# A change to a kernel

A Trainium2 kernel in Tile. Each change is traced through the code before it is run; then its result is given, and at the end why.

## The inputs

From the reference program:

~~~python
D_MODEL = 1024
BATCH = 1
SEQ = 256
DEPTH = 1
HEAD_DIM = 64
RMS_EPS = 1e-6
NEG_INF = -1e30
ATTN_SCALE = HEAD_DIM ** -0.5
POOL_WIDTH = 512
POOL_GROUPS = 4
POOL_GROUP_DIM = POOL_WIDTH // POOL_GROUPS
POOL_WINDOWS = (2, 4, 8, 16)
SWA_Q_HEADS = 8
SWA_KV_HEADS = 2
SWA_GROUP = SWA_Q_HEADS // SWA_KV_HEADS
SWA_WINDOW = 128
SWA_BLOCK = 128
SWA_WIDTH = SWA_Q_HEADS * HEAD_DIM
SWA_KV_WIDTH = SWA_KV_HEADS * HEAD_DIM
MOBA_HEADS = 8
MOBA_BLOCK = 256
MOBA_TOPK = 3
MOBA_Q_CHUNK = 64
MOBA_WIDTH = MOBA_HEADS * HEAD_DIM
N_BRANCH = 3
IN_SIZES = (POOL_WIDTH, POOL_WIDTH,
            SWA_WIDTH, SWA_KV_WIDTH, SWA_KV_WIDTH, SWA_WIDTH,
            MOBA_WIDTH, MOBA_WIDTH, MOBA_WIDTH, MOBA_WIDTH,
            N_BRANCH * D_MODEL)
IN_WIDTH = sum(IN_SIZES)
DEPTH_2 = 2
CHUNK = 64
LEFT_CHUNKS = 8
BAND_CHUNKS = LEFT_CHUNKS + 1
BAND = BAND_CHUNKS * CHUNK
MIX_WIDTH = D_MODEL
RWKV_WIDTH = MIX_WIDTH // 2
ATT_WIDTH = MIX_WIDTH - RWKV_WIDTH
DECAY_LORA = 64
def setup_inputs(seed=0):
    out = dict(first_inputs(seed))
    for name, value in second_inputs(seed + 1).items():
        if name != "x":
            out[name + "_2"] = value
    return out
def setup_inputs(seed=0):
    import zlib
    import numpy as np
    out = dict(_drawn_inputs(seed))
    spreads = {}
    factors = {'sink_logits': 8.0,
     'l0_a0_2': 3.565,
     'l0_k_k_2': 4.249,
     'l0_lnx_b_2': 6.618,
     'l1_pw1_b_2': 6.966,
     'l1_dw_b_2': 3.564,
     'l1_ln_b_2': 7.48,
     'l1_pw2_b_2': 4.721}
    for name, (base, spread) in spreads.items():
        noise = np.random.default_rng([zlib.crc32(name.encode()), seed]).standard_normal(out[name].shape)
        drawn = base * np.exp(spread * noise) if base else spread * noise
        out[name] = __import__('jax').numpy.asarray(drawn.astype(out[name].dtype))
    for name, factor in factors.items():
        out[name] = (out[name] * factor).astype(out[name].dtype)
    return out
~~~

## The kernel

This version passes the check below. Parts that the changes do not touch are left out, as marked.

~~~python
import math
from contextlib import ExitStack
import numpy as np
import concourse.bass as bass
import concourse.tile as tile
from concourse import mybir
from concourse._compat import with_exitstack
F32 = mybir.dt.float32
F32R = mybir.dt.float32r
BF16 = mybir.dt.bfloat16
AF = mybir.ActivationFunctionType
ALU = mybir.AluOpType
AX = mybir.AxisListType
P = 128
S = 256
KT = 8
NEG = -1e30
EXP_HALF = math.exp(-0.5)
IN1_BLOCKS = (
    list(range(18, 22)) + list(range(22, 26)) + list(range(26, 30)) + list(range(8, 12)) + [12, 13]
    + list(range(0, 8)) + list(range(14, 18)) + list(range(30, 34)) + list(range(34, 58))
)
IN2_BLOCKS = [4, 5, 6, 7, 12, 0, 1, 2, 3, 8, 9, 10, 11, 14, 15, 16, 17, 13] + list(range(18, 26))
NQ = 6
NWARM = 12
SWA_PERM = [0, 4, 1, 5, 2, 6, 3, 7]
PK = {}
_PK_FIELDS = [
    ("norm_g", 8), ("final_norm_g", 8), ("pool_scale", 4), ("sink", 8), ("l0_norm_mix", 8), ("mu", 14),
    ("w0", 4), ("a0", 4), ("k_k", 4), ("k_a", 4), ("r_k", 4), ("lnx_w", 4), ("lnx_b", 4),
    ("l0_norm_ffn", 8), ("l1_norm_mix", 8), ("pw1_b", 16), ("dw_b", 8), ("ln_w", 8), ("ln_b", 8),
    ("pw2_b", 8), ("l1_norm_ffn", 8), ("final_norm", 8), ("dw", 248), ("taps", 8 * 4 * NQ),
]
_o = 0
for _n, _w in _PK_FIELDS:
    PK[_n] = (_o, _w)
    _o += _w
NPK = _o
CS = {}
_CS_FIELDS = [
    ("ident", 128), ("bones", 128), ("reset", 256), ("mq", 128), ("mk", 128),
    ("mdT", 64), ("eye64", 64), ("eye16", 256), ("sel", 4), ("hs", 32), ("hb", 128), ("eye32", 32),
]
_o = 0
for _n, _w in _CS_FIELDS:
    CS[_n] = (_o, _w)
    _o += _w
NCS = _o
def _consts():
    p = np.arange(P)[:, None]
    c = np.zeros((P, NCS), np.float32)
    def put(name, value):
        o, w = CS[name]
        c[:, o:o + w] = value
    r = p % 64
    j = np.arange(64)[None, :]
    put("ident", np.eye(P))
    put("bones", p // 64 == np.arange(P)[None, :] // 64)
    put("reset", np.broadcast_to(np.arange(S)[None, :] % 64 != 0, (P, S)))
    upper = r < j
    same = r // 16 == j // 16
    put("mq", np.concatenate([-1.0 * (upper & ~same), 1.0 * (r <= j)], 1))
    put("mk", np.concatenate([1.0 * upper, 1.0 * (r <= j)], 1))
    put("mdT", 1.0 * (upper & same))
    put("eye64", r == j)
    put("eye16", np.eye(16).reshape(1, 256))
    put("eye32", np.arange(32)[None, :] == p % 32)
    put("sel", np.concatenate([p % 2 == 0, p % 2 == 1, p // 32 % 2 == 0, p // 32 % 2 == 1], 1))
    put("hs", np.arange(32)[None, :] == p // 64)
    put("hb", np.arange(P)[None, :] // 64 == p % 32)
    k = np.arange(S)[None, :]
    moba = np.where(k <= 128 + p, 0.0, NEG)
    swa = np.where((k <= 128 + p) & (k > p), 0.0, NEG)
    swa[:, 128:] = moba[:, 128:]
    inv = [np.broadcast_to(1.0 / np.minimum(np.arange(S) + 1, w), (P, S)) for w in (2, 4, 8, 16)]
    early = np.concatenate([moba, swa] + inv, 1).astype(np.float32)
    return c, early
def _blocks(w, blocks):
    k, n = w.shape
    a = w.reshape(k // P, P, n // P, P).transpose(2, 1, 0, 3)
    return a[blocks].reshape(len(blocks), P, -1)
def _chan(v):
    return v.reshape(-1, P).T
def layout(d):
    x = d["x"][0]
    out = {"xT": x.T.reshape(KT, P, S).transpose(1, 0, 2)}
    w_in = d["w_in"][0].copy()
    for base in (1024, 1792):
        w_in[:, base:base + 512] = d["w_in"][0][:, base:base + 512].reshape(1024, 8, 64)[:, SWA_PERM].reshape(1024, 512)
    w_b = d["w_proj_b"][0].reshape(8, 64, 1024)[SWA_PERM].reshape(512, 1024)
    proj = np.concatenate([_blocks(w, list(range(8))).reshape(8, P, 4, P)
                           for w in (d["w_proj_a"][0], w_b, d["w_proj_c"][0])], 2)
    proj = proj.reshape(4, 2, P, 12, P).transpose(0, 2, 1, 3, 4).reshape(4, P, 3, 1024)
    proj = proj.transpose(0, 2, 1, 3).reshape(12, P, 1024)
    wo = _blocks(d["l0_w_out_2"], list(range(8))).reshape(4, 2, P, 2, 4, P)
    wo = wo.transpose(3, 0, 2, 1, 4, 5).reshape(8, P, 1024)
    def down(w):
        a = _blocks(w, list(range(8))).reshape(8, P, 4, 1024)
        return a.transpose(0, 2, 1, 3).reshape(32, P, 1024)
    pw2 = d["l1_pw2_2"]
    tail = _blocks(pw2[512:], list(range(8))).reshape(4, 2, P, 512).transpose(0, 2, 1, 3).reshape(4, P, 1024)
    pw2 = np.concatenate([pw2[:512].reshape(4, P, 1024), tail], 0)
    glu = [b for m in range(8) for b in (m, m + 8)]
    out["wall"] = np.concatenate([
        _blocks(w_in, IN1_BLOCKS), proj, _blocks(d["w_out"][0], list(range(8))),
        _blocks(d["l0_w_in_2"], IN2_BLOCKS), wo,
        _blocks(d["l0_ffn_up_2"], list(range(32))), down(d["l0_ffn_down_2"]),
        _blocks(d["l1_pw1_2"], glu), pw2,
        _blocks(d["l1_ffn_up_2"], list(range(32))), down(d["l1_ffn_down_2"]),
    ], 0)
    pk = np.zeros((P, NPK), np.float32)
    def put(name, value):
        o, w = PK[name]
        pk[:, o:o + w] = value
    put("norm_g", _chan(d["norm_g"][0]))
    put("final_norm_g", _chan(d["final_norm_g"]))
    put("pool_scale", _chan(d["pool_scale"][0]))
    put("sink", np.broadcast_to(d["sink_logits"][0][SWA_PERM], (P, 8)))
    put("l0_norm_mix", _chan(d["l0_norm_mix_2"]))
    put("mu", _chan(d["l0_shift_mu_2"]))
    for n in ("w0", "a0", "k_k", "k_a", "r_k", "lnx_w", "lnx_b", "norm_ffn"):
        name = "l0_norm_ffn" if n == "norm_ffn" else n
        put(name, _chan(d[f"l0_{n}_2"]))
    for n in ("norm_mix", "pw1_b", "dw_b", "ln_w", "ln_b", "pw2_b", "norm_ffn"):
        name = f"l1_{n}" if n.startswith("norm") else n
        put(name, _chan(d[f"l1_{n}_2"]))
    put("final_norm", _chan(d["final_norm_2"]))
    put("dw", d["l1_dw_2"].T.reshape(KT, P, 31).transpose(1, 0, 2).reshape(P, 248))
    t = d["l1_dw_2"][:4 * NQ].reshape(NQ, 4, KT, 4, 32)
    put("taps", t.transpose(1, 4, 2, 0, 3).reshape(P, -1))
    out["pk"] = pk
    out["cst"], out["early"] = _consts()
    out["lora"] = np.concatenate([np.concatenate([d["l0_w2_2"], d["l0_a2_2"]], 0), d["l0_g2_2"]], 1)
    out["poolw"] = d["pool_w"][0].transpose(1, 0, 2).reshape(P, 512)
    rb = d["l0_rel_bias_2"][:, ::-1]
    rb = np.concatenate([np.repeat(rb[:, :1], 127, 1), rb, np.repeat(rb[:, -1:], 128, 1)], 1)
    out["rel"] = np.stack([rb[:, 127 - p:127 - p + S] for p in range(P)])
    return {k: np.ascontiguousarray(v) for k, v in out.items()}
IN_NAMES = ["xT", "wall", "pk", "cst", "early", "poolw", "lora", "rel"]
NUNITS = 264
DEPTH = 3
RAW = 2
class Weights:
    def __init__(self, nc, wall, raw, hl):
        self.nc, self.wall, self.raw, self.hl = nc, wall, raw, hl
        self.rawt = {}
        self.ready = {}
        self.loaded = 0
        self.n = 0
    def load(self, g):
        nc = self.nc
        while self.loaded <= min(g, NUNITS // RAW - 1):
            i = self.loaded
            t = self.raw.tile([P, RAW, 1024], F32, tag="raw", name=f"raw{i}")
            src = self.wall[i * RAW:(i + 1) * RAW].rearrange("g p f -> p g f")
            if i == 0:
                nc.sync.dma_start(t[:, 0, 0:512], src[:, 0, 0:512])
                nc.sync.dma_start(t[:, 0, 512:1024], src[:, 0, 512:1024])
                nc.sync.dma_start(t[:, 1], src[:, 1])
            elif i < 3:
                nc.sync.dma_start(t[:, 0], src[:, 0])
                nc.sync.dma_start(t[:, 1], src[:, 1])
            else:
                nc.sync.dma_start(t, src)
            self.rawt[i] = t
            self.loaded += 1
    def upto(self, u):
        nc = self.nc
        while self.n <= min(u, NUNITS - 1):
            n = self.n
            g, j = divmod(n, RAW)
            self.load(g)
            src = self.rawt[g][:, j, :]
            hi = self.hl.tile([P, 1024], F32R, tag="wh", name=f"wh{n}")
            lo = self.hl.tile([P, 1024], F32R, tag="wl", name=f"wl{n}")
            for a, b in ([(0, 512), (512, 1024)] if n < 2 else [(0, 1024)]):
                nc.scalar.activation(hi[:, a:b], src[:, a:b], AF.Copy)
                nc.vector.tensor_tensor(lo[:, a:b], src[:, a:b], hi.bitcast(F32)[:, a:b], op=ALU.subtract)
            self.ready[n] = (hi, lo)
            self.n += 1
    def get(self, u, ahead=DEPTH):
        self.upto(u + ahead)
        return self.ready.pop(u)
def drain(*gens):
    live = list(gens)
    while live:
        for g in list(live):
            if next(g, "end") == "end":
                live.remove(g)
@with_exitstack
def network(ctx: ExitStack, tc, xT, wall, pk, cst, early, poolw, lora, rel, out):
    nc = tc.nc
    V, A, G, T = nc.vector, nc.scalar, nc.gpsimd, nc.tensor
    keep = ctx.enter_context(tc.tile_pool(name="keep", bufs=1))
    rawp = ctx.enter_context(tc.tile_pool(name="rawp", bufs=3))
    hlp = ctx.enter_context(tc.tile_pool(name="hlp", bufs=DEPTH + 1))
    act = ctx.enter_context(tc.tile_pool(name="act", bufs=1))
    psm = ctx.enter_context(tc.tile_pool(name="psm", bufs=1, space=bass.MemoryType.PSUM))
    uid = [0]
    def nm(s):
        uid[0] += 1
        return f"{s}{uid[0]}"
    def s4(name, dt=F32):
        return act.tile([P, 4, S], dt, tag="s4", bufs=26, name=nm(name))
    def s1w(name):
        return act.tile([P, 288], F32, tag="s1", bufs=18, name=nm(name))
    def s1(name):
        return s1w(name)[:, :S]
    PS = {"mm": 3, "at": 3, "aux": 2}
    def psum(tag, name):
        return psm.tile([P, 512], F32, tag=tag, bufs=PS[tag], name=nm(name))
    def mmps(name):
        return psum("mm", name)[:, :S]
    pkt = keep.tile([P, NPK], F32, name="pkt")
    cs = keep.tile([P, NCS], F32, name="cs")
    xr = keep.tile([P, KT, S], F32, name="xr")
    eps = keep.tile([P, 4], F32, name="eps")
    ones = keep.tile([P, P], F32, name="ones")
    warm2 = keep.tile([P, 1], F32, name="warm2")
    V.memset(eps[:, 0:1], 1e-6)
    V.memset(eps[:, 1:2], 1e-5)
    V.memset(eps[:, 2:3], 64e-5)
    V.memset(eps[:, 3:4], 1e-12)
    W = Weights(nc, wall, rawp, hlp)
    A.activation(warm2, eps[:, 0:1], AF.Sqrt)
    warm = act.tile([P, 512], BF16, tag="s1", bufs=18, name="warm")
    V.memset(warm, 0.0)
    V.memset(ones, 1.0)
    nc.scalar.dma_start(pkt[:, 0:KT], pk[:, 0:KT])
    nc.sync.dma_start(xr[:, 0:2], xT[:, 0:2])
    nc.scalar.dma_start(xr[:, 2:4], xT[:, 2:4])
    W.load(0)
    nc.scalar.dma_start(xr[:, 4:8], xT[:, 4:8])
    W.load(1)
    nc.sync.dma_start(pkt[:, KT:], pk[:, KT:])
    W.load(2)
    nc.sync.dma_start(cs, cst)
    wps = psum("aux", "warm")
    for i in range(NWARM):
        T.matmul(wps, warm[:, :P], warm, start=True, stop=True)
    def par(name, i):
        o, _ = PK[name]
        return pkt[:, o + i:o + i + 1]
    def parw(name):
        o, w = PK[name]
        return pkt[:, o:o + w]
    def con(name):
        o, w = CS[name]
        return cs[:, o:o + w]
    ident = con("ident")
    def mm(ps, l, r, start, stop, **kw):
        T.matmul(ps, l, r, start=start, stop=stop, **kw)
    def split(h, l, src, gain=None):
        if gain is None:
            A.activation(h, src, AF.Copy)
            V.tensor_tensor(l, src, h.bitcast(F32), op=ALU.subtract)
        else:
            A.activation(h, src, AF.Copy, scale=gain)
            V.scalar_tensor_tensor(l, src, gain, h.bitcast(F32), op0=ALU.mult, op1=ALU.subtract)
    class Pair:
        def __init__(self, name, n=KT):
            self.h = [s4(name + "h", F32R) for _ in range(n // 4)]
            self.l = [s4(name + "l", F32R) for _ in range(n // 4)]
        def at(self, k):
            return self.h[k // 4][:, k % 4, :], self.l[k // 4][:, k % 4, :]
        def put(self, k, src, gain=None):
            h, l = self.at(k)
            split(h, l, src, gain)
    def tiles(ps, w, off, pair, kts, first, last, **kw):
        hi, lo = w
        for i, kt in enumerate(kts):
            wh = hi[:, (off + i) * P:(off + i + 1) * P]
            wl = lo[:, (off + i) * P:(off + i + 1) * P]
            xh, xl = pair.at(kt)
            st = first and i == 0
            sp = last and i == len(kts) - 1
            mm(ps, wh, xh, st, False, **kw)
            mm(ps, wh, xl, False, False, **kw)
            mm(ps, wl, xh, False, sp, **kw)
    class Norm:
        def __init__(self, eng=None):
            self.acc = None
            self.eng = eng or V
        def add(self, src, gain=None):
            g = 1.0 if gain is None else gain
            if self.acc is None:
                self.acc = s1("acc")
                A.activation(self.acc, src, AF.Square, scale=g)
            else:
                sq = s1("sq")
                A.activation(sq, src, AF.Square, scale=g)
                self.eng.tensor_tensor(self.acc, self.acc, sq, op=ALU.add)
        def total(self):
            ps = psum("aux", "ss")[:, :S]
            mm(ps, ones, self.acc, True, True)
            return ps
    last_sd = [None]
    def rsq(src, scale, epsi, name):
        sd = s1("sd")
        last_sd[0] = A.activation(sd, src, AF.Sqrt, scale=scale, bias=eps[:, epsi:epsi + 1]).ins
        R = s1(name)
        V.reciprocal(R, sd)
        return R
    def rsq_wide(parts, scale, epsi):
        ss = psum("aux", "ss")[:, 0:2]
        for b in range(2):
            for i, src in enumerate(parts):
                mm(ss[:, b:b + 1], src[:, b * P:(b + 1) * P], ones[:, 0:1], b == 0 and i == 0, i == len(parts) - 1,
                   skip_group_check=True)
        st = act.tile([P, 8], F32, tag="st", bufs=6, name=nm("st"))
        last_sd[0] = A.activation(st[:, 0:2], ss, AF.Sqrt, scale=scale, bias=eps[:, epsi:epsi + 1]).ins
        V.reciprocal(st[:, 2:4], st[:, 0:2])
        R = psum("aux", "R")[:, :S]
        for b in range(2):
            mm(R[:, b * P:(b + 1) * P], st[:, 2 + b:3 + b].to_broadcast([P, P]), ident, b == 0, True, skip_group_check=True)
        return R
    unit = [0]
    def nextw(ahead=DEPTH):
        unit[0] += 1
        return W.get(unit[0] - 1, ahead)
    def lin_steps(pair, done):
        ps = mmps("lin")
        w = nextw()
        for k in range(8):
            tiles(ps, (w[0][:, k * P:], w[1][:, k * P:]), 0, pair, [k], k == 0, k == 7)
            if k == 7:
                done(ps)
            yield
    def lin8(pair, tag="mm", ahead=DEPTH):
        ps = psum(tag, "lin")[:, :S]
        tiles(ps, nextw(ahead), 0, pair, range(8), True, True)
        return ps
    def evac(dst, pair, R, tag="mm"):
        V.tensor_tensor(dst, lin8(pair, tag), R, op=ALU.mult)
    def tokens(dst, src, n):
        for b in range(2):
            ps = psum("aux", "tok")
            for i in range(n):
                T.transpose(ps[:, i * P:(i + 1) * P], src[:, i, b * P:(b + 1) * P], ident)
            A.activation(dst[:, b, :n * P], ps[:, :n * P], AF.Copy)
    last_exp = [None]
    class Head:
        def __init__(self, q, k, vt, vo, e, mask, po, sink=None, done=None):
            self.__dict__.update(q=q, k=k, vt=vt, vo=vo, e=e, mask=mask, po=po, sink=sink, done=done)
            self.rows = slice(64 * e, 64 * e + 64)
        def scores(self):
            q, k, mask, sink, rows = self.q, self.k, self.mask, self.sink, self.rows
            ps = psum("at", "sc")
            mm(ps[:, 0:256], q[rows, 128:256], k[rows, :], True, True)
            mm(ps[:, 256:384], q[rows, 0:128], k[rows, 0:128], True, True)
            sm = act.tile([P, 384], F32, tag="sm", bufs=4, name=nm("sm"))
            st = act.tile([P, 8], F32, tag="st", bufs=6, name=nm("st"))
            init = NEG if sink is None else sink
            V.tensor_tensor_reduce(sm[:, 0:256], ps[:, 0:256], mask, scale=0.125, scalar=init,
                                   op0=ALU.add, op1=ALU.max, accum_out=st[:, 0:1])
            V.tensor_tensor_reduce(sm[:, 256:384], ps[:, 256:384], mask[:, 128:256], scale=0.125, scalar=init,
                                   op0=ALU.add, op1=ALU.max, accum_out=st[:, 1:2])
            V.tensor_scalar(st[:, 2:4], st[:, 0:2], -1.0, None, op0=ALU.mult)
# ... lines 359 to 367 left out
        def flip(self):
            pt = psum("at", "pt")
            for i in range(3):
                T.transpose(pt[:, i * P:(i + 1) * P], self.sm[:, i * P:(i + 1) * P], ident)
            self.pT = act.tile([P, 384], F32, tag="pT", bufs=3, name=nm("pT"))
            A.activation(self.pT, pt[:, 0:384], AF.Copy)
        def values(self):
            vt, pT, rows = self.vt, self.pT, self.rows
            vo = slice(self.vo, self.vo + 64)
            po = self.po()
            mm(po[rows, 128:256], vt[:, 0, vo], pT[:, 0:128], True, False)
            mm(po[rows, 128:256], vt[:, 1, vo], pT[:, 128:256], False, True)
            mm(po[rows, 0:128], vt[:, 0, vo], pT[:, 256:384], True, True)
            if self.done:
                self.done(po)
    def heads(specs, lag=1):
        hs = []
        n = len(specs)
        for i in range(n + lag + 1):
# ... lines 387 to 392 left out
            if i < n:
                hs.append(specs[i]())
                hs[i].scores()
                yield
    def pairs(q, k, vt, dst, kslot, vslot, mask, sink=None, lag=1, tag="at"):
        specs = []
        for pr in range(4):
            box = []
            def po(box=box):
                if not box:
                    box.append(psum(tag, "po"))
                return box[0]
            for e in range(2):
                def done(p, pr=pr):
                    A.activation(dst[:, pr, :], p[:, :S], AF.Copy)
                def make(pr=pr, e=e, po=po, done=done if e else None):
                    return Head(q[:, pr, :], k[:, kslot(pr), :], vt, vslot(pr, e), e, mask(pr, e), po,
                                sink=sink(pr, e) if sink else None, done=done)
# ... lines 411 to 419 left out
    cq, ck, cv = s4("cq"), s4("ck"), s4("cv")
    with tc.manual_schedule(engines={mybir.EngineType.PE}):
        first = [lin8(x1, t, 0) for t in ("mm", "mm")]
        first.append(lin8(x1, "mm", 1))
        sq = [s4("sq"), s4("sq")]
        for i in range(2):
            A.activation(sq[i], xr[:, 4 * i:4 * i + 4], AF.Square)
        V.tensor_tensor(sq[0], sq[0], sq[1], op=ALU.add)
# ... lines 428 to 453 left out
    def step(gen):
        for _ in range(3):
            next(gen, None)
# ... lines 457 to 477 left out
        src = ax[g][:, :16 + S]
# ... lines 479 to 491 left out
    for _ in swa:
# ... lines 493 to 515 left out
    g12 = keep.tile([P, KT], F32, name="g12")
    omu = keep.tile([P, 14], F32, name="omu")
    oma = keep.tile([P, 4], F32, name="oma")
# ... lines 519 to 553 left out
    RR = rsq(nb.total(), 1.0 / 1024, 3, "RR")
    Ra = s1("Ra")
    A.activation(Ra, na.total(), AF.Sqrt, scale=1.0 / 1024, bias=eps[:, 0:1])
# ... lines 557 to 562 left out
    def shifted(dst, block, ps):
        u, d = s1("sh"), s1w("dif")
        G.memset(d[:, 0:1], 0.0)
        V.tensor_tensor(u, ps, RR, op=ALU.mult)
        A.activation(d[:, 1:S + 1], u, AF.Copy, scale=par("mu", block))
        def rest():
            V.scalar_tensor_tensor(dst, u, omu[:, block:block + 1], d[:, 0:S], op0=ALU.mult, op1=ALU.add)
        return rest
# ... lines 571 to 575 left out
        sq = s1("sq")
        A.activation(sq, rk_[:, pr, :], AF.Square, scale=par("k_k", pr))
        mm(pn[32 * pr:32 * pr + 32, :], con("hs"), sq, True, True, tile_position=(0, 32 * pr))
# ... lines 579 to 598 left out
        mm(ps, con("hb")[q, :], rn[q, :], True, True, tile_position=(32 * pr, 0))
# ... lines 600 to 602 left out
    V.tensor_tensor(sw, cum, sw, op=ALU.subtract)
    A.activation(ei, cum, AF.Exp, scale=EXP_HALF)
    A.activation(sw, sw, AF.Exp, scale=-EXP_HALF)
    A.activation(cum, cum, AF.Exp, scale=-EXP_HALF)
# ... lines 607 to 609 left out
    def ara(pr):
        return ar[pr // 2].rearrange("p (a b) s -> p a b s", a=2)[:, pr % 2]
    for pr in range(4):
        V.tensor_tensor(ara(pr)[:, 0, :], kk[:, pr, :], sw[:, pr, :], op=ALU.mult)
    V.tensor_tensor(kk, kk, ag, op=ALU.mult)
    V.tensor_tensor(kk, kk, ei, op=ALU.mult)
    for pr in range(4):
        V.tensor_tensor(ara(pr)[:, 1, :], rr_[:, pr, :], cum[:, pr, :], op=ALU.mult)
    ends = keep.tile([P, 4, 4], F32, name="ends")
    V.tensor_copy(ends, cum.rearrange("p a (n t) -> p n a t", n=4)[:, :, :, 63])
    be, ka = kk, ei
    def half(e):
        return slice(64 * e, 64 * e + 64)
    def each():
        for pr in range(4):
            for e in range(2):
                yield pr, e, half(e)
    halves = (half(0), half(1))
    def b4(m, w):
        return m[:, None, :].to_broadcast([P, 4, w])
    def v64(t):
        return t.rearrange("p (a b) -> p a b", a=4)
    eye = con("eye64")
    turn = [0]
    def sps(name):
        turn[0] += 1
        return psum(("aux", "at")[turn[0] % 2], name)
    def stage(l, r, name, tag=None):
        ps = (psum(tag, name) if tag else sps(name))[:, :S]
        for pr, e, rows in each():
            mm(ps[rows, pr * 64:pr * 64 + 64], l(rows, pr), r(rows, pr), True, True)
        return ps
    def flat(t):
        return lambda rows, pr: t[rows, pr * 64:pr * 64 + 64]
    def plain(ps, name, eng="a"):
        t = s1(name)
        if eng == "a":
            A.activation(t, ps, AF.Copy)
        else:
            V.tensor_copy(t, ps)
        return t
    def plus_eye(ps, name):
        t = s1(name)
        V.tensor_tensor(v64(t), v64(ps), b4(eye, 64), op=ALU.add)
        return t
# ... lines 655 to 657 left out
    def QB(n):
        return qbs[n // 2][:, n % 2]
    def QK(n):
        return qks[n // 2][:, n % 2]
    def turn64(dst, src, r):
        if r.start == 0:
            T.transpose(dst, src, ident[r, r])
        else:
            mm(dst, src, ident[r, r], True, True)
    def chunk_tokens(dst, src, name):
        for n2 in range(2):
            ps = psum("at", name)
            for c in range(2):
                for pr, e, r in each():
                    n = n2 * 2 + c
                    turn64(ps[r, c * S + pr * 64:c * S + pr * 64 + 64], src[r, pr, n * 64:(n + 1) * 64], r)
            A.activation(dst[:, 2 * n2:2 * n2 + 2, :], ps.rearrange("p (a b) -> p a b", a=2), AF.Copy)
# ... lines 675 to 680 left out
        V.tensor_copy(X, con("eye16"))
# ... lines 682 to 690 left out
        so, _ = CS["sel"]
# ... lines 692 to 707 left out
    def kappas():
        for n in range(4):
            tk = slice(n * 64, (n + 1) * 64)
            pk_ = psum("mm", "pk")
            for pr, e, r in each():
                mm(pk_[r, pr * P:(pr + 1) * P], ka[r, pr, tk], ara(pr)[r, :, tk], True, True)
                if pr == 1 and e == 1:
                    yield
            V.tensor_tensor(QK(n).rearrange("p a b c -> p a (b c)"), pk_.rearrange("p (a b) -> p a b", a=4),
                            b4(con("mk"), P), op=ALU.mult)
            yield
    def keys():
        for i in range(4):
            yield from lin_steps(x2, lambda ps: V.tensor_tensor(ak[:, i, :], ps, RR, op=ALU.mult))
    def fill():
        gens = [keys(), kappas()]
        for _ in range(8):
# ... lines 725 to 747 left out
    def more(n):
        for _ in range(n):
            next(filler, None)
    for pr in range(4):
        A.activation(ag[:, pr, :], ag[:, pr, :], AF.Identity, scale=par("k_a", pr), bias=oma[:, pr:pr + 1])
    V.tensor_tensor(rk_, rk_, ag, op=ALU.mult)
    with tc.manual_schedule(engines={mybir.EngineType.PE}):
# ... lines 755 to 771 left out
            V.tensor_tensor(v64(t), pbv[:, :, 0:64], b4(con("mdT"), 64), op=ALU.mult)
# ... lines 773 to 777 left out
        def on(k):
            for _ in range(k):
                next(steps, None)
        on(8)
        V.tensor_tensor(ei, rk_, ei, op=ALU.mult)
# ... lines 783 to 797 left out
    gs = act.tile([P, 48], F32, tag="gs", bufs=1, name=nm("gs"))
# ... lines 799 to 801 left out
    def output(n):
        tk = slice(n * 64, (n + 1) * 64)
        py = psum("aux", "py")[:, :S]
        for pr in range(4):
            c = slice(pr * 64, pr * 64 + 64)
            for r in halves:
                mm(py[r, c], QK(n)[r, pr, 1, :], vt[r, n, c], True, False)
            if n:
                for r in halves:
                    mm(py[r, c], ara(pr)[r, 1, tk], Ss[n][r, c], False, False)
            for r in halves:
                mm(py[r, c], QB(n)[r, pr, 1, :], us[n][r, c], False, True)
            if pr % 2 == 1:
                more(1)
        g0, g1 = gs[:, n * 4:n * 4 + 4], gs[:, 16 + n * 4:20 + n * 4]
        V.reduce_sum(g0, v64(py), axis=AX.X)
        V.tensor_scalar(g0, g0, 1.0 / 64, None, op0=ALU.mult)
        yd, ysq = s1("yd"), s1("ysq")
        V.tensor_tensor(v64(yd), v64(py), g0[:, :, None].to_broadcast([P, 4, 64]), op=ALU.subtract)
        A.activation(ysq, yd, AF.Square)
        V.reduce_sum(g1, v64(ysq), axis=AX.X)
        last_sqrt[0] = A.activation(g1, g1, AF.Sqrt, scale=1.0 / 64, bias=eps[:, 2:3]).ins
        g2 = gs[:, 32 + n * 4:36 + n * 4]
        V.reciprocal(g2, g1)
        V.tensor_tensor(v64(yd), v64(yd), g2[:, :, None].to_broadcast([P, 4, 64]), op=ALU.mult)
        yds.append(yd)
    def finish(n):
        tk = slice(n * 64, (n + 1) * 64)
        pyT = psum("aux", "pyT")[:, :S]
        for pr, e, r in each():
            turn64(pyT[r, pr * 64:pr * 64 + 64], yds[n][r, pr * 64:pr * 64 + 64], r)
        yo = s1("yo")
        V.tensor_tensor(v64(yo), v64(pyT), parw("lnx_w")[:, :, None].to_broadcast([P, 4, 64]), op=ALU.mult)
        V.tensor_tensor(v64(yo), v64(yo), bon[:, :, tk], op=ALU.add)
        V.tensor_tensor(v64(yo), v64(yo), gg[:, :, tk], op=ALU.mult)
        A.activation(yw.h[0][:, :, tk], v64(yo), AF.Copy)
        V.tensor_tensor(yw.l[0][:, :, tk], v64(yo), yw.h[0].bitcast(F32)[:, :, tk], op=ALU.subtract)
    with tc.manual_schedule(engines={mybir.EngineType.PE}):
        ee, eet, eeti, e2i, wf = ({} for _ in range(5))
        NT = s4("nT")
# ... lines 842 to 855 left out
        for n in range(4):
            A.activation(NT[:, n, :], stage(flat(wf[n]), flat(x0t[:, n, :]), "nt"), AF.Copy, scale=-1.0)
            more(2)
        Ss, us = [None], []
        for n in range(4):
            tk = slice(n * 64, (n + 1) * 64)
            ST = Ss[n]
            pz = psum("at", "pz")[:, :S]
            for pr in range(4):
                c = slice(pr * 64, pr * 64 + 64)
                for r in halves:
                    mm(pz[r, c], QK(n)[r, pr, 0, :], vt[r, n, c], True, ST is None)
                if ST is not None:
                    for r in halves:
                        mm(pz[r, c], ara(pr)[r, 0, tk], ST[r, c], False, True)
            zz = plain(pz, "zz", "v")
            more(2)
            uu = plain(stage(flat(NT[:, n, :]), flat(zz), "uu", "at"), "uu", "v")
            us.append(uu)
            more(2)
            if n < 3:
                pS = psum("at", "pS")[:, :S]
                for pr in range(4):
                    c = slice(pr * 64, pr * 64 + 64)
                    for r in halves:
                        mm(pS[r, c], kat[r, n, c], vt[r, n, c], True, False)
                    for r in halves:
                        mm(pS[r, c], bet[r, n, c], uu[r, c], False, True)
                sn = s1("sn")
                prev = pS
                if ST is not None:
                    V.tensor_tensor(sn, pS, ST, op=ALU.add)
                    prev = sn
                V.tensor_tensor(v64(sn), v64(prev), ends[:, n, :, None].to_broadcast([P, 4, 64]), op=ALU.mult)
                Ss.append(sn)
                output(n)
                if n:
# ... lines 893 to 897 left out
    finish(3)
    V.reciprocal(Ra, Ra)
    for i in range(2):
        G.tensor_scalar(relw[i], relw[i], 8.0, None, op0=ALU.mult)
        G.memset(relw[i][0:64, :, 192:256], NEG)
    avt = s4("avt").rearrange("p (b c) s -> p b (c s)", b=2)
    oa = s4("oa")
    for m in range(KT):
        V.scalar_tensor_tensor(xr[:, m, :], xr[:, m, :], par("final_norm_g", m), Ra, op0=ALU.mult, op1=ALU.mult)
    def wo_steps():
        for m in range(KT):
            ps = mmps("wo")
            if m % 2 == 0:
                w = nextw()
            for k in range(4):
                i = (m % 2) * 4 + k
                tiles(ps, (w[0][:, i * P:], w[1][:, i * P:]), 0, yw, [k], k == 0, k == 3)
                if k == 3:
                    V.tensor_tensor(xr[:, m, :], ps, xr[:, m, :], op=ALU.add)
                yield
    wos = wo_steps()
    with tc.issue_after(last_sqrt[0]), tc.manual_schedule(engines={mybir.EngineType.PE}):
        tokens(avt, av, 4)
        for i, _ in enumerate(pairs(aq, ak, avt, oa, lambda pr: pr, lambda pr, e: pr * 128 + e * 64,
                                    lambda pr, e: relw[(2 * pr + e) // 4][:, (2 * pr + e) % 4, :], lag=2, tag="aux")):
            for _ in range((0, 6, 1)[i] if i < 3 else (2, 1, 1)[i % 3]):
                next(wos, None)
        for _ in wos:
# ... lines 926 to 929 left out
    x3 = Pair("x3")
    for m in range(KT):
        ps = mmps("wo")
        if m % 2 == 0:
            w3 = nextw()
        tiles(ps, w3, (m % 2) * 4, yw, range(4, 8), True, True)
        V.tensor_tensor(xr[:, m, :], ps, xr[:, m, :], op=ALU.add)
        x3.put(m, xr[:, m, :], par("l0_norm_ffn", m))
        n3.add(xr[:, m, :])
    def ffn(pair, norm, after):
        sd = Pair("sd", 32)
        R2 = None
        for f in range(32):
            ps = lin8(pair)
            r = s1("r")
            A.activation(r, ps, AF.Relu)
            sq = s1("s")
            V.tensor_tensor(sq, r, r, op=ALU.mult)
            h, l = sd.at(f)
            A.activation(h, r, AF.Square)
            V.tensor_tensor(l, sq, h.bitcast(F32), op=ALU.subtract)
            if f == 1:
                R = rsq(norm.total(), 1.0 / 1024, 0, "Rf")
                R2 = s1("R2")
                V.tensor_tensor(R2, R, R, op=ALU.mult)
        for m in range(KT):
            ps = mmps("dn")
            for q in range(4):
                tiles(ps, nextw(), 0, sd, range(q * 8, q * 8 + 8), q == 0, q == 3)
            t = s1("t")
            V.tensor_tensor(t, ps, R2, op=ALU.mult)
            V.tensor_tensor(xr[:, m, :], xr[:, m, :], t, op=ALU.add)
            after(m)
    n4 = Norm()
    x4 = Pair("x4")
    def after0(m):
        x4.put(m, xr[:, m, :], par("l1_norm_mix", m))
        n4.add(xr[:, m, :])
    ffn(x3, n3, after0)
    pmean = psum("aux", "pmean")[:, :S]
    cvt_ = [s4("cv"), s4("cv")]
    NPE = 4 * NQ
    turns = 0
    def dwc(m, t):
        o = PK["dw"][0] + m * 31 + t
        return pkt[:, o:o + 1]
    ahead = [lin8(x4), lin8(x4)]
    R4 = rsq(n4.total(), 1.0 / 1024, 0, "R4")
    for m in range(KT):
        pa, pg = ahead
        at, gt = s1("at"), s1("gt")
        V.tensor_tensor(gt, pg, R4, op=ALU.mult)
        V.tensor_tensor(at, pa, R4, op=ALU.mult)
        A.activation(gt, gt, AF.Sigmoid, bias=par("pw1_b", 8 + m))
        u = s1w("u")
        G.memset(u[:, 0:30], 0.0)
        V.scalar_tensor_tensor(u[:, 30:286], at, par("pw1_b", m), gt, op0=ALU.add, op1=ALU.mult)
        Sd = s4("S").rearrange("p a s -> p (a s)")[:, :NQ * P].rearrange("p (n c) -> p n c", c=32)
        V.tensor_tensor(Sd, con("eye32")[:, None, :].to_broadcast([P, 4 * NQ, 32]),
                        parw("taps")[:, m * 4 * NQ:(m + 1) * 4 * NQ, None].to_broadcast([P, 4 * NQ, 32]), op=ALU.mult)
        wide = S + 4 * NQ - 4
        Gs = []
        for g in range(4):
            t = s1w("G")
            Gs.append(t)
            for j in range(4):
                a, z = t[32 * j:32 * j + 32, :wide], u[32 * g:32 * g + 32, j:j + wide]
                turns += 1
                if turns % 8 == 0 or m == KT - 1 and turns % 2 == 0:
                    V.tensor_copy(a, z)
                else:
                    A.activation(a, z, AF.Copy)
        if m < KT - 1:
            ahead = [lin8(x4, "mm"), lin8(x4, "mm")]
        pc = psum("at", "pc")[:, :S]
        c0 = cvt_[m // 4][:, m % 4, :]
        for q in range(NQ):
            for g in range(4):
                r = slice(32 * g, 32 * g + 32)
                mm(pc[r, :], Sd[:, 4 * q + g, :], Gs[g][:, 4 * q:4 * q + S], q == 0, q == NQ - 1,
                   tile_position=(0, 32 * g))
        V.tensor_scalar(c0, u[:, NPE:NPE + S], dwc(m, NPE), par("dw_b", m), op0=ALU.mult, op1=ALU.add)
        for i in range(NPE + 1, 31):
            V.scalar_tensor_tensor(c0, u[:, i:i + S], dwc(m, i), c0, op0=ALU.mult, op1=ALU.add)
        V.tensor_tensor(c0, c0, pc, op=ALU.add)
        mm(pmean, ones, c0, m == 0, m == KT - 1)
    mean = s1("mean")
    A.activation(mean, pmean, AF.Copy, scale=1.0 / 1024)
    sqs = [s4("sq"), s4("sq")]
    for i in range(4):
        c2 = cvt_[i // 2][:, 2 * (i % 2):2 * (i % 2) + 2, :]
        s2 = sqs[i // 2][:, 2 * (i % 2):2 * (i % 2) + 2, :]
        V.tensor_tensor(c2, c2, mean[:, None, :].to_broadcast([P, 2, S]), op=ALU.subtract)
        A.activation(s2, c2, AF.Square)
    for i in range(2):
        V.tensor_tensor(sqs[i][:, 0:2, :], sqs[i][:, 0:2, :], sqs[i][:, 2:4, :], op=ALU.add)
    V.tensor_tensor(sqs[0][:, 0:2, :], sqs[0][:, 0:2, :], sqs[1][:, 0:2, :], op=ALU.add)
    pv = psum("aux", "pv")[:, :S]
    for i in range(2):
        mm(pv, ones, sqs[0][:, i, :], i == 0, i == 1)
    RL = rsq(pv, 1.0 / 1024, 1, "RL")
    with tc.issue_after(last_sd[0]):
        A.activation(act.tile([P, 8], F32, tag="st", bufs=6, name=nm("st"))[:, 0:1], eps[:, 0:1], AF.Silu)
    cp = Pair("cp")
    for m in range(KT):
        c0 = cvt_[m // 4][:, m % 4, :]
        V.tensor_tensor(c0, c0, RL, op=ALU.mult)
        A.activation(c0, c0, AF.Silu, scale=par("ln_w", m), bias=par("ln_b", m))
        cp.put(m, c0)
    n5 = Norm()
    x5 = Pair("x5")
    banks = [psum(t, "pw2") for t in ("at", "at", "at", "mm")]
    def region(m):
        return banks[m // 2][:, (m % 2) * S:(m % 2) * S + S]
    for k in range(4):
        w = nextw()
        for m in range(KT):
            tiles(region(m), (w[0][:, m * P:(m + 1) * P], w[1][:, m * P:(m + 1) * P]), 0, cp, [k],
                  k == 0 and m % 2 == 0, False, skip_group_check=True)
    for m in range(KT):
        if m % 2 == 0:
            w3 = nextw()
        tiles(region(m), w3, (m % 2) * 4, cp, range(4, 8), False, True, skip_group_check=True)
        if m % 2 == 1:
            for j in (m - 1, m):
                V.scalar_tensor_tensor(xr[:, j, :], region(j), par("pw2_b", j), xr[:, j, :], op0=ALU.add, op1=ALU.add)
                x5.put(j, xr[:, j, :], par("l1_norm_ffn", j))
                n5.add(xr[:, j, :])
    n6 = Norm()
    ys = [s4("y") for _ in range(2)]
    squares = []
    def after1(m):
        V.tensor_scalar(ys[m // 4][:, m % 4, :], xr[:, m, :], par("final_norm", m), None, op0=ALU.mult)
        if m < KT - 1:
            n6.add(xr[:, m, :])
        else:
            squares.append(s1("sq"))
            A.activation(squares[0], xr[:, m, :], AF.Square)
    ffn(x5, n5, after1)
    R6 = rsq_wide([n6.acc] + squares, 1.0 / 1024, 0)
    for i in range(4):
        y = ys[i // 2][:, 2 * (i % 2):2 * (i % 2) + 2, :]
        V.tensor_tensor(y, y, R6[:, None, :].to_broadcast([P, 2, S]), op=ALU.mult)
        nc.sync.dma_start(out[:, 2 * i:2 * i + 2], y)
def kernel(**inputs):
    import concourse.bacc as _bacc
    import concourse.tile as _tile
    from concourse.bass_utils import run_bass_kernel_spmd as _run
    laid = layout({k: np.asarray(v) for k, v in inputs.items()})
    nc = _bacc.Bacc("TRN2", target_bir_lowering=False, num_devices=1)
    arrays, args = {}, []
    for name in IN_NAMES:
        a = laid[name]
        arrays[f"in_{name}_dram"] = a
        args.append(nc.dram_tensor(f"in_{name}_dram", a.shape, mybir.dt.from_np(a.dtype), kind="ExternalInput").ap())
    args.append(nc.dram_tensor("out_0_dram", (P, KT, S), F32, kind="ExternalOutput").ap())
    with _tile.TileContext(nc) as tc:
        network(tc, *args)
    r = _run(nc, [arrays], core_ids=[0])
    got = r.results[0]["out_0_dram"]
    return np.ascontiguousarray(got.transpose(1, 0, 2).reshape(KT * P, S).T)[None]
~~~

## The check

Each version is built for the chip and then run in the instruction-level simulator with its race detector on. The run must end, and the outputs must be finite and agree with the reference within bounds. A version can fail by a data race, a semaphore race, a deadlock, NaN or inf, wrong values, a read of memory that it has not written, or a refusal by the build. The simulator fills memory that was never written with NaN and refuses most reads of bytes that still belong to an earlier tile. Tile gives a tile its slot at its first write; tiles of one tag take their slots in the order in which the code first writes them, while other ready work may be reordered; a deadlock over slots is found when the kernel is built.

## Change 1, to the kernel above

~~~diff
--- before.py
+++ after.py
@@ -29,7 +29,7 @@
     ("norm_g", 8), ("final_norm_g", 8), ("pool_scale", 4), ("sink", 8), ("l0_norm_mix", 8), ("mu", 14),
     ("w0", 4), ("a0", 4), ("k_k", 4), ("k_a", 4), ("r_k", 4), ("lnx_w", 4), ("lnx_b", 4),
     ("l0_norm_ffn", 8), ("l1_norm_mix", 8), ("pw1_b", 16), ("dw_b", 8), ("ln_w", 8), ("ln_b", 8),
-    ("pw2_b", 8), ("l1_norm_ffn", 8), ("final_norm", 8), ("dw", 248), ("taps", 8 * 4 * NQ),
+    ("pw2_b", 8), ("l1_norm_ffn", 8), ("final_norm", 8), ("dw", 248),
 ]
 _o = 0
 for _n, _w in _PK_FIELDS:
@@ -39,7 +39,7 @@
 CS = {}
 _CS_FIELDS = [
     ("ident", 128), ("bones", 128), ("reset", 256), ("mq", 128), ("mk", 128),
-    ("mdT", 64), ("eye64", 64), ("eye16", 256), ("sel", 4), ("hs", 32), ("hb", 128), ("eye32", 32),
+    ("mdT", 64), ("eye64", 64), ("eye16", 256), ("sel", 4), ("hs", 32), ("hb", 128),
 ]
 _o = 0
 for _n, _w in _CS_FIELDS:
@@ -64,7 +64,6 @@
     put("mdT", 1.0 * (upper & same))
     put("eye64", r == j)
     put("eye16", np.eye(16).reshape(1, 256))
-    put("eye32", np.arange(32)[None, :] == p % 32)
     put("sel", np.concatenate([p % 2 == 0, p % 2 == 1, p // 32 % 2 == 0, p // 32 % 2 == 1], 1))
     put("hs", np.arange(32)[None, :] == p // 64)
     put("hb", np.arange(P)[None, :] // 64 == p % 32)
@@ -127,7 +126,10 @@
     put("final_norm", _chan(d["final_norm_2"]))
     put("dw", d["l1_dw_2"].T.reshape(KT, P, 31).transpose(1, 0, 2).reshape(P, 248))
     t = d["l1_dw_2"][:4 * NQ].reshape(NQ, 4, KT, 4, 32)
-    put("taps", t.transpose(1, 4, 2, 0, 3).reshape(P, -1))
+    diag = np.zeros((4, 32, KT, NQ, 4, 32), np.float32)
+    for c in range(32):
+        diag[:, c, :, :, :, c] = t[..., c].transpose(1, 2, 0, 3)
+    out["taps"] = diag.reshape(P, KT, -1)
     out["pk"] = pk
     out["cst"], out["early"] = _consts()
     out["lora"] = np.concatenate([np.concatenate([d["l0_w2_2"], d["l0_a2_2"]], 0), d["l0_g2_2"]], 1)
@@ -136,7 +138,7 @@
     rb = np.concatenate([np.repeat(rb[:, :1], 127, 1), rb, np.repeat(rb[:, -1:], 128, 1)], 1)
     out["rel"] = np.stack([rb[:, 127 - p:127 - p + S] for p in range(P)])
     return {k: np.ascontiguousarray(v) for k, v in out.items()}
-IN_NAMES = ["xT", "wall", "pk", "cst", "early", "poolw", "lora", "rel"]
+IN_NAMES = ["xT", "wall", "pk", "cst", "early", "poolw", "lora", "rel", "taps"]
 NUNITS = 264
 DEPTH = 3
 RAW = 2
@@ -188,7 +190,7 @@
             if next(g, "end") == "end":
                 live.remove(g)
 @with_exitstack
-def network(ctx: ExitStack, tc, xT, wall, pk, cst, early, poolw, lora, rel, out):
+def network(ctx: ExitStack, tc, xT, wall, pk, cst, early, poolw, lora, rel, taps, out):
     nc = tc.nc
     V, A, G, T = nc.vector, nc.scalar, nc.gpsimd, nc.tensor
     keep = ctx.enter_context(tc.tile_pool(name="keep", bufs=1))
@@ -966,74 +968,128 @@
         x4.put(m, xr[:, m, :], par("l1_norm_mix", m))
         n4.add(xr[:, m, :])
     ffn(x3, n3, after0)
-    pmean = psum("aux", "pmean")[:, :S]
-    cvt_ = [s4("cv"), s4("cv")]
+    psf = psum("aux", "half")[:, :S]
+    cs_ = [s4("cv"), s4("cv")]
     NPE = 4 * NQ
     turns = 0
+    def conv(m):
+        return cs_[m // 4][:, m % 4, :]
     def dwc(m, t):
         o = PK["dw"][0] + m * 31 + t
         return pkt[:, o:o + 1]
-    ahead = [lin8(x4), lin8(x4)]
-    R4 = rsq(n4.total(), 1.0 / 1024, 0, "R4")
-    for m in range(KT):
-        pa, pg = ahead
-        at, gt = s1("at"), s1("gt")
-        V.tensor_tensor(gt, pg, R4, op=ALU.mult)
-        V.tensor_tensor(at, pa, R4, op=ALU.mult)
-        A.activation(gt, gt, AF.Sigmoid, bias=par("pw1_b", 8 + m))
-        u = s1w("u")
-        G.memset(u[:, 0:30], 0.0)
-        V.scalar_tensor_tensor(u[:, 30:286], at, par("pw1_b", m), gt, op0=ALU.add, op1=ALU.mult)
-        Sd = s4("S").rearrange("p a s -> p (a s)")[:, :NQ * P].rearrange("p (n c) -> p n c", c=32)
-        V.tensor_tensor(Sd, con("eye32")[:, None, :].to_broadcast([P, 4 * NQ, 32]),
-                        parw("taps")[:, m * 4 * NQ:(m + 1) * 4 * NQ, None].to_broadcast([P, 4 * NQ, 32]), op=ALU.mult)
-        wide = S + 4 * NQ - 4
-        Gs = []
-        for g in range(4):
-            t = s1w("G")
-            Gs.append(t)
-            for j in range(4):
-                a, z = t[32 * j:32 * j + 32, :wide], u[32 * g:32 * g + 32, j:j + wide]
-                turns += 1
-                if turns % 8 == 0 or m == KT - 1 and turns % 2 == 0:
-                    V.tensor_copy(a, z)
-                else:
-                    A.activation(a, z, AF.Copy)
-        if m < KT - 1:
-            ahead = [lin8(x4, "mm"), lin8(x4, "mm")]
-        pc = psum("at", "pc")[:, :S]
-        c0 = cvt_[m // 4][:, m % 4, :]
-        for q in range(NQ):
+    Sd = {}
+    def load_taps(m):
+        t = s4("S").rearrange("p a s -> p (a s)")[:, :NQ * P]
+        nc.sync.dma_start(t, taps[:, m])
+        Sd[m] = t.rearrange("p (n c) -> p n c", c=32)
+    load_taps(0)
+    load_taps(1)
+    sums = [None]
+    first_sum = [True]
+    def token_sums(col, src):
+        if sums[0] is None:
+            sums[0] = psum("aux", "sums")[:, 0:4]
+        for b in range(2):
+            mm(sums[0][:, col + b:col + b + 1], src[:, b * P:(b + 1) * P], ones[:, 0:1], first_sum[0], False,
+               skip_group_check=True)
+            first_sum[0] = False
+    origin = keep.tile([P, S], F32, name="origin")
+    sq2 = s4("sq")
+    def centre(i):
+        c2 = cs_[i // 2][:, 2 * (i % 2):2 * (i % 2) + 2, :]
+        if i < 2:
+            V.tensor_tensor(c2, c2, origin[:, None, :].to_broadcast([P, 2, S]), op=ALU.subtract)
+        if i == 0:
+            A.activation(sq2[:, 0:2, :], c2, AF.Square)
+        else:
+            A.activation(sq2[:, 2:4, :], c2, AF.Square)
+            V.tensor_tensor(sq2[:, 0:2, :], sq2[:, 0:2, :], sq2[:, 2:4, :], op=ALU.add)
+    with tc.manual_schedule(engines={mybir.EngineType.PE}):
+        ahead = [lin8(x4), lin8(x4)]
+        R4 = rsq(n4.total(), 1.0 / 1024, 0, "R4")
+        for m in range(KT):
+            pa, pg = ahead
+            at, gt = s1("at"), s1("gt")
+            V.tensor_tensor(gt, pg, R4, op=ALU.mult)
+            V.tensor_tensor(at, pa, R4, op=ALU.mult)
+            A.activation(gt, gt, AF.Sigmoid, bias=par("pw1_b", 8 + m))
+            u = s1w("u")
+            G.memset(u[:, 0:30], 0.0)
+            V.scalar_tensor_tensor(u[:, 30:286], at, par("pw1_b", m), gt, op0=ALU.add, op1=ALU.mult)
+            wide = S + 4 * NQ - 4
+            Gs = []
             for g in range(4):
-                r = slice(32 * g, 32 * g + 32)
-                mm(pc[r, :], Sd[:, 4 * q + g, :], Gs[g][:, 4 * q:4 * q + S], q == 0, q == NQ - 1,
-                   tile_position=(0, 32 * g))
-        V.tensor_scalar(c0, u[:, NPE:NPE + S], dwc(m, NPE), par("dw_b", m), op0=ALU.mult, op1=ALU.add)
-        for i in range(NPE + 1, 31):
-            V.scalar_tensor_tensor(c0, u[:, i:i + S], dwc(m, i), c0, op0=ALU.mult, op1=ALU.add)
-        V.tensor_tensor(c0, c0, pc, op=ALU.add)
-        mm(pmean, ones, c0, m == 0, m == KT - 1)
-    mean = s1("mean")
-    A.activation(mean, pmean, AF.Copy, scale=1.0 / 1024)
-    sqs = [s4("sq"), s4("sq")]
-    for i in range(4):
-        c2 = cvt_[i // 2][:, 2 * (i % 2):2 * (i % 2) + 2, :]
-        s2 = sqs[i // 2][:, 2 * (i % 2):2 * (i % 2) + 2, :]
-        V.tensor_tensor(c2, c2, mean[:, None, :].to_broadcast([P, 2, S]), op=ALU.subtract)
-        A.activation(s2, c2, AF.Square)
-    for i in range(2):
-        V.tensor_tensor(sqs[i][:, 0:2, :], sqs[i][:, 0:2, :], sqs[i][:, 2:4, :], op=ALU.add)
-    V.tensor_tensor(sqs[0][:, 0:2, :], sqs[0][:, 0:2, :], sqs[1][:, 0:2, :], op=ALU.add)
-    pv = psum("aux", "pv")[:, :S]
-    for i in range(2):
-        mm(pv, ones, sqs[0][:, i, :], i == 0, i == 1)
-    RL = rsq(pv, 1.0 / 1024, 1, "RL")
-    with tc.issue_after(last_sd[0]):
-        A.activation(act.tile([P, 8], F32, tag="st", bufs=6, name=nm("st"))[:, 0:1], eps[:, 0:1], AF.Silu)
+                t = s1w("G")
+                Gs.append(t)
+                for j in range(4):
+                    a, z = t[32 * j:32 * j + 32, :wide], u[32 * g:32 * g + 32, j:j + wide]
+                    turns += 1
+                    if turns % 8 == 0 or m == KT - 1 and turns % 2 == 0:
+                        V.tensor_copy(a, z)
+                    else:
+                        A.activation(a, z, AF.Copy)
+            c0 = conv(m)
+            A.activation(c0, u[:, NPE:NPE + S], AF.Identity, scale=dwc(m, NPE), bias=par("dw_b", m))
+            for i in range(NPE + 1, 31):
+                V.scalar_tensor_tensor(c0, u[:, i:i + S], dwc(m, i), c0, op0=ALU.mult, op1=ALU.add)
+            if m >= 4:
+                V.tensor_tensor(c0, c0, origin, op=ALU.subtract)
+            if m < KT - 1:
+                ahead = [lin8(x4, "mm"), lin8(x4, "mm")]
+            if 1 <= m <= 4:
+                mm(psf, ones, conv(m - 1), m == 1, m == 4)
+                if m == 4:
+                    A.activation(origin, psf, AF.Copy, scale=1.0 / 512)
+            elif m >= 5:
+                token_sums(0, conv(m - 1))
+            if m == 5:
+                centre(0)
+            if m == 6:
+                centre(1)
+            if m == KT - 1:
+                centre(2)
+                sq = s1("sq")
+                A.activation(sq, conv(6), AF.Square)
+                for i in range(2):
+                    token_sums(2, sq2[:, i, :])
+                token_sums(2, sq)
+            pc = psum("at", "pc")[:, :S]
+            for q in range(NQ):
+                for g in range(4):
+                    r = slice(32 * g, 32 * g + 32)
+                    mm(pc[r, :], Sd[m][:, 4 * q + g, :], Gs[g][:, 4 * q:4 * q + S], q == 0, q == NQ - 1,
+                       tile_position=(0, 32 * g))
+            if m < KT - 2:
+                load_taps(m + 2)
+            V.tensor_tensor(c0, c0, pc, op=ALU.add)
+        busy = psum("at", "busy")[:, :S]
+        def idle(n):
+            for _ in range(n):
+                mm(busy, x4.h[0][:, 0, :P], x4.h[0][:, 0, :], True, True)
+        idle(6)
+        sq = s1("sq")
+        A.activation(sq, conv(7), AF.Square)
+        token_sums(0, conv(7))
+        token_sums(2, sq)
+        st = act.tile([P, 8], F32, tag="st", bufs=6, name=nm("st"))
+        A.activation(st[:, 0:2], sums[0][:, 0:2], AF.Square, scale=1.0 / 1024)
+        V.scalar_tensor_tensor(st[:, 2:4], sums[0][:, 2:4], 1.0 / 1024, st[:, 0:2], op0=ALU.mult, op1=ALU.subtract)
+        sd = A.activation(st[:, 2:4], st[:, 2:4], AF.Sqrt, bias=eps[:, 1:2]).ins
+        with tc.issue_after(sd):
+            A.activation(act.tile([P, 8], F32, tag="st", bufs=6, name=nm("st"))[:, 0:1], eps[:, 0:1], AF.Silu)
+        V.reciprocal(st[:, 4:6], st[:, 2:4])
+        V.scalar_tensor_tensor(st[:, 6:8], sums[0][:, 0:2], -1.0 / 1024, st[:, 4:6], op0=ALU.mult, op1=ALU.mult)
+        idle(8)
+        RL = psum("aux", "RL").rearrange("p (a s) -> p a s", a=2)
+        for i in range(4):
+            mm(RL[:, i // 2, (i % 2) * P:(i % 2 + 1) * P], st[:, 4 + i:5 + i].to_broadcast([P, P]), ident, i == 0, i == 3,
+               skip_group_check=True)
+        idle(16)
     cp = Pair("cp")
     for m in range(KT):
-        c0 = cvt_[m // 4][:, m % 4, :]
-        V.tensor_tensor(c0, c0, RL, op=ALU.mult)
+        c0 = conv(m)
+        V.tensor_tensor(c0, c0, RL[:, 0, :], op=ALU.mult)
+        V.tensor_tensor(c0, c0, RL[:, 1, :], op=ALU.add)
         A.activation(c0, c0, AF.Silu, scale=par("ln_w", m), bias=par("ln_b", m))
         cp.put(m, c0)
     n5 = Norm()
~~~

### Trace

1. The diff, in order.
- `_PK_FIELDS` loses "taps" (192 columns) and `_CS_FIELDS` loses "eye32" (32 columns).
- `_consts` drops the `put("eye32", ...)`.
- `layout` builds `diag` (4, 32, 8, 6, 4, 32) and stores it as `out["taps"]`, (128, 8, 768).
- `IN_NAMES` and the `network` signature gain `taps` before `out`.
- `pmean` becomes `psf` (tag aux), `cvt_` becomes `cs_`, and `load_taps` brings `Sd` by sync DMA into s4 tiles.
- `token_sums` adds into an aux tile, columns 0 to 3. New tiles are `origin` (keep, [P, 256]) and `sq2` (s4). `centre` subtracts `origin` and squares.
- The m loop moves under a manual PE schedule. The first tap is now a ScalarE Identity, and `if m >= 4` subtracts `origin` from `c0`.
- The statistics come from `sums`, `idle` matmuls write `busy` (tag at), and `RL` is a PSUM tile with two halves.
- The cp loop does a multiply and an add from `RL`.

2. Host layout. `t` has axes (q, j, m, g, c). `t[..., c].transpose(1, 2, 0, 3)` gives (j, m, q, g), which is the shape of `diag[:, c, :, :, :, c]`, (4, 8, 6, 4). On partition 32j+c, element (4q+g)*32+c' is the tap when c' = c and 0 otherwise. The old product of `eye32` and `taps` gave the same numbers. Arguments follow `IN_NAMES`, so `taps` binds correctly. This closes.

3. Space. `pkt` shrinks by 768 bytes and `cs` by 128, while `origin` adds 1024, for a net growth of 128 bytes per partition. The visible total is:
- rawp 24576, hlp 32768, s4 26*4096 = 106496, s1 18*1152 = 20736;
- sm 6144, pT 4608, st 192, gs 192;
- keep: pkt 406*4 = 1624, cs 1316*4 = 5264, xr 8192, eps 16, ones 512, warm2 4, g12/omu/oma/ends 168, origin 1024, together 16804.

The sum is 212516, against about 208 KiB = 212992 (the Trainium skill, SBUF page). That leaves a few hundred bytes before padding. Left-out lines may allocate more, so the sum is not complete; a refusal for space stays possible but is not shown.

4. s4 slots and the sync queue. At the end of the first `ffn`, sd holds 16 slots, x4 holds 4, and x3 (4) is done after the up phase. `load_taps(0)` and `load_taps(1)` fit within 26. First writes then run S0, S1, cv0, S2 and onward, with cv1 at m=4 and sq2 at m=5. Roughly 4 + 2 + 3 + 1 slots are live. Each `Sd[m]` is last read by the matmuls of trip m. No cycle appears.

5. Aux slots (2). First writes come in the order `ss` from `n4.total()`, `psf` at m=1, `sums` at m=5, `RL` at the end. `ss` is free after the square root of `R4`, so `sums` can take its place. `psf` is last read at m=4, so `RL` can take that one. `n5` comes later. Closed.

6. PE order and mm slots (3). At m=0 the two `ahead` banks are read by the `gt` and `at` operations, which need only `R4`. `n4.total()` precedes the next pair on the PE. The next pair at trip m needs one spare slot and one that these reads release. Neither waits for a later PE instruction. Closed.

7. Accumulation in `sums`. The first matmul, column 0 with b=0, has start true and clears the bank's bits. Columns 1, 2 and 3 have start false and find clear bits, so they overwrite first and add later. The PSUM page of the Trainium skill names this idiom for groups in disjoint columns. `RL` does the same with i == 0. No later start falls in either bank. Closed.

8. The algebra intended. `psf` sums conv(0) to conv(3), and 1/512 gives their mean. After centring, these four sum to zero, so the sums of conv(4) to conv(7) minus `origin`, over 1024, give the remaining mean. Squares come from `centre(0..2)` for channels blocks 0 to 5, then conv(6) and conv(7), all eight. `st[:, 4:6]` is 1/sd and `st[:, 6:8]` is minus mean over sd, and the matmuls spread them along tokens. Every VectorE instruction here has one PSUM tensor input at most. The algebra holds provided `origin` is final before each subtraction.

9. Is it? `origin` has one writer: `A.activation(origin, psf, AF.Copy, scale=1.0 / 512)`, inside `if m == 4`. Its readers are `centre(0)` at m=5, `centre(1)` at m=6, and `V.tensor_tensor(c0, c0, origin, op=ALU.subtract)` for m >= 4. Trips by hand:
- m=0: `c0` is formed, no read of `origin`, no psf matmul.
- m=1: psf starts with conv(0). m=3: psf adds conv(2).
- m=4: Identity writes `c0`, the taps 25 to 30 add in, then `if m >= 4:` is true and the subtraction reads all of `origin`. Only after that come `ahead`, `mm(psf, ones, conv(3), False, True)` and the activation that writes `origin`.
- m=5: the subtraction and `centre(0)` follow the write.
- m=7: likewise.

10. Can scheduling place the m=4 write ahead of that read? Dependencies follow the traced order. The read is traced first, so the later activation is a write after a read and is made to wait for the subtraction. The manual schedule governs only PE, and nothing reverses the pair. No memset or DMA touches `origin` before it, and it is a new tile in `keep` under its own name, so no earlier write of that tile stands in for it. The m=4 subtraction therefore reads 1024 bytes per partition that this tile never received.

11. Consequence. Memory never written holds NaN in the simulator, and conv(4) would carry it into `sums`, `RL` and every output. The unwritten read itself comes first. It is not a race, since the two accesses are ordered, only in the wrong direction.

12. Remaining places. `busy` is written and never read, with legal operands from x4. Its at slot is released before the three at banks of pw2 need it. `ln_w` and `ln_b` are applied by Silu as before. The dummy Silu follows `sd`. Nothing further is found.

13. Weighing. The m=4 read of `origin` before its only write is certain on every schedule, while the space question in step 3 is only possible. The forecast is a failure by reading memory that was never written, with NaN as its downstream form.

Verdict before the run: it reads memory that it has not written, or goes out of bounds (chance of passing: 3 in 100).

### Result

The version read memory that it had not written, or went out of bounds.

~~~text
RuntimeError: Attempt to read data for sbuf tensor origin_7828 (id: 858) accessed memory that's uninitialized
~~~

## Why change 1 failed

Another version passed the same check. Against the failing version:

~~~diff
--- before.py
+++ after.py
@@ -1032,8 +1032,6 @@
             A.activation(c0, u[:, NPE:NPE + S], AF.Identity, scale=dwc(m, NPE), bias=par("dw_b", m))
             for i in range(NPE + 1, 31):
                 V.scalar_tensor_tensor(c0, u[:, i:i + S], dwc(m, i), c0, op0=ALU.mult, op1=ALU.add)
-            if m >= 4:
-                V.tensor_tensor(c0, c0, origin, op=ALU.subtract)
             if m < KT - 1:
                 ahead = [lin8(x4, "mm"), lin8(x4, "mm")]
             if 1 <= m <= 4:
@@ -1053,6 +1051,8 @@
                 for i in range(2):
                     token_sums(2, sq2[:, i, :])
                 token_sums(2, sq)
+            if m >= 4:
+                V.tensor_tensor(c0, c0, origin, op=ALU.subtract)
             pc = psum("at", "pc")[:, :S]
             for q in range(NQ):
                 for g in range(4):
~~~

The message names `origin`, and only one access fits it. On trip m = 4, `if m >= 4: V.tensor_tensor(c0, c0, origin, op=ALU.subtract)` comes right after the loop over taps 25 to 30. The only writer, `A.activation(origin, psf, AF.Copy, scale=1.0 / 512)`, stands further down the same trip, after `mm(psf, ones, conv(m - 1), m == 1, m == 4)` adds conv(3). `origin` is a fresh `keep` tile with no memset or DMA. The deciding rule comes from the code and the check's rule that a read of unwritten memory is refused: tracing makes the later write wait for this read, so no schedule can put the write first.

The repair deletes the subtraction there and places the same lines after the `if m == KT - 1` block, before `pc`. At m = 4 the read then follows the write. conv(4) to conv(7) are still centred before any later `token_sums`, `centre(2)` or square uses them, and the addition of `pc` still follows. This cures the order and does not merely silence the check.

A chip would be harmed, by the code: conv(4) would lose whatever bytes the slot held instead of the mean, so its channels, the token statistics and every output would be wrong. Not run on a chip.

The trace in hindsight. The forecast was right, and by the real cause. Step 9 decided it by walking trip m = 4 in source order, and step 10 closed the escape that scheduling might put the write first. The byte total of step 3 recounts to 212516, with a few hundred left below about 208 KiB. Left-out lines kept that sum open, but the failing version was built and reached the simulator, so neither space nor a slot deadlock refused it. The passing version has the same tiles. Its pass also supports the `sums` and `RL` start flags of step 7 and the algebra of step 8, in the simulator only. Step 11's spread of NaN was not run, since the read was refused first.

To carry over. When a loop body produces a value on one trip and uses it from that same trip on, walk that boundary trip line by line and check that the write stands above the first read; traced dependencies preserve a wrong order.
